# A change to a kernel

A Trainium2 kernel in raw Bass. Each change is traced through the code before it is run; then its result is given, and at the end why.

## The inputs

From the reference program:

~~~python
D_MODEL = 1024
BATCH = 1
SEQ = 1024
DEPTH = 2
N_A = DEPTH // 2
N_B = DEPTH - N_A
RET_HEADS = 4
RET_QK_DIM = D_MODEL // RET_HEADS
RET_V_DIM = 2 * D_MODEL // RET_HEADS
RET_CHUNK = 128
ROPE_BASE = 10000.0
RET_IN_WIDTH = 2 * RET_HEADS * RET_QK_DIM + 2 * RET_HEADS * RET_V_DIM
FOX_HEADS = 16
FOX_HEAD_DIM = D_MODEL // FOX_HEADS
Q_BLOCK = 128
FORGET_BIAS_CENTER = 2.0
D_FF = 4 * D_MODEL
EPS = 1e-6
MAX_POS_OFFSET = 4096
kernel_name = "yoco_retention_forgetting_attention_adaln"
_drawn_inputs = setup_inputs
def setup_inputs(seed: int = 0) -> dict:
    key = jax.random.key(seed)
    ks = jax.random.split(key, 24)
    f32 = jnp.float32
    D = D_MODEL
    def w(k, shape, fan_in, s=1.0):
        return jax.random.normal(k, shape, f32) * (s * fan_in ** -0.5)
    def gain(k, shape):
        return 1.0 + 0.02 * jax.random.normal(k, shape, f32)
    x = jax.random.normal(ks[0], (BATCH, SEQ, D), f32)
    c = jax.random.normal(ks[1], (BATCH, D), f32)
    offset = jax.random.randint(ks[2], (BATCH, 1), 0, MAX_POS_OFFSET, dtype=jnp.int32)
    positions = offset + jnp.arange(SEQ, dtype=jnp.int32)[None, :]
    return {
        "x": x,
        "c": c,
        "positions": positions,
        "norm_mix_gain": gain(ks[3], (DEPTH, D)),
        "norm_mlp_gain": gain(ks[4], (DEPTH, D)),
        "w_ada": w(ks[5], (DEPTH, D, 6 * D), D, 0.5),
        "b_ada": 0.02 * jax.random.normal(ks[6], (DEPTH, 6 * D), f32),
        "w_mlp_in": w(ks[7], (DEPTH, D, D_FF), D),
        "w_mlp_out": w(ks[8], (DEPTH, D_FF, D), D_FF),
        "ret_w_in": w(ks[9], (N_A, D, RET_IN_WIDTH), D),
        "ret_norm_gain": gain(ks[10], (N_A, RET_HEADS, RET_V_DIM)),
        "ret_w_out": w(ks[11], (N_A, RET_HEADS * RET_V_DIM, D), RET_HEADS * RET_V_DIM),
        "kv_norm_gain": gain(ks[12], (D,)),
        "kv_w_ada": w(ks[13], (D, 2 * D), D, 0.5),
        "kv_b_ada": 0.02 * jax.random.normal(ks[14], (2 * D,), f32),
        "kv_w": w(ks[15], (D, 2 * D + FOX_HEADS), D),
        "forget_bias": FORGET_BIAS_CENTER + 0.1 * jax.random.normal(ks[16], (FOX_HEADS,), f32),
        "k_norm_gain": gain(ks[17], (FOX_HEAD_DIM,)),
        "fox_w_in": w(ks[18], (N_B, D, 2 * D), D),
        "q_norm_gain": gain(ks[19], (N_B, FOX_HEAD_DIM)),
        "fox_w_out": w(ks[20], (N_B, D, D), D),
    }
def setup_inputs(seed=0):
    import zlib
    import numpy as np
    out = dict(_drawn_inputs(seed))
    spreads = {}
    factors = {'norm_mix_gain': 7.494,
     'norm_mlp_gain': 4.746,
     'ret_norm_gain': 8.0,
     'kv_norm_gain': 31.413,
     'kv_b_ada': 8.0,
     'forget_bias': 8.0,
     'k_norm_gain': 32.922,
     'q_norm_gain': 32.906}
    for name, (base, spread) in spreads.items():
        noise = np.random.default_rng([zlib.crc32(name.encode()), seed]).standard_normal(out[name].shape)
        drawn = base * np.exp(spread * noise) if base else spread * noise
        out[name] = __import__('jax').numpy.asarray(drawn.astype(out[name].dtype))
    for name, factor in factors.items():
        out[name] = (out[name] * factor).astype(out[name].dtype)
    return out
~~~

## The kernel

This version passes the check below. Parts that the changes do not touch are left out, as marked.

~~~python
from contextlib import ExitStack
import numpy as np
import concourse.bass as bass
from concourse import mybir
ALU = mybir.AluOpType
ACT = mybir.ActivationFunctionType
AX = mybir.AxisListType
F32 = mybir.dt.float32
F32R = mybir.dt.float32r
BF16 = mybir.dt.bfloat16
I32 = mybir.dt.int32
P = 128
D = 1024
S = 1024
KT = D // P
HALF = 512
# ... lines 17 to 21 left out
FOX_HEADS = 16
# ... lines 23 to 27 left out
W_MLP0 = 32
W_FK, W_FV = 64, 68
W_FQ, W_OG = 72, 76
W_FOX = 80
W_MLP1 = 84
# ... lines 33 to 39 stand in the diff
class Tally:
    def __init__(self, sem):
        self.sem, self.n, self.run = sem, 0, 0
    def add(self, ins):
        ins.then_inc(self.sem, 1)
# ... lines 45 to 55 left out
def build(nc, x, vec_a, vec_b, forget_bias, positions, w_ada, kv_w_ada, w_mlp_in, w_mlp_out, ret_w_in,
          ret_w_out, kv_w, fox_w_in, fox_w_out, ret_decay, out):
    with ExitStack() as ctx:
        def sem(name):
            return ctx.enter_context(nc.semaphore(name))
        def sb(name, shape, dt=F32):
            return ctx.enter_context(nc.sbuf_tensor(name, shape, dt))
        def region(nbytes, *layouts):
            base, sets = nc.sbuf_base, []
            for layout in layouts:
                with ExitStack() as scope:
                    sets.append([scope.enter_context(nc.sbuf_tensor(n, s, d)) for n, s, d in layout])
                    assert nc.sbuf_base - base <= nbytes + 64, (layout[0][0], nc.sbuf_base - base)
# ... lines 69 to 81 stand in the diff
            [("z_hi", [P, 4, S], F32R), ("z_lo", [P, 4, S], F32R)],
            [("stage", [P, 6, S], F32), ("cosT", [P, S], F32), ("sinT", [P, S], F32)],
            [("under_stage", [P, 6, S], F32), ("wf_hi", [P, KT, P], F32R), ("wf_lo", [P, KT, P], F32R)])
        w_raw = sb("w_raw", [P, 2, 2048])
        w_hi = sb("w_hi", [P, 2, 2048], F32R)
        w_lo = sb("w_lo", [P, 2, 2048], F32R)
        misc = sb("misc", [P, 5, S])
        rstd = sb("rstd", [P, S])
# ... lines 90 to 96 stand in the diff
        rows_b = sb("rows_b", [67, P])
        ada = sb("ada", [P, 112])
        bias_a = sb("bias_a", [P, 112])
        vec = sb("vec", [P, 67])
        c_act = sb("c_act", [P, KT])
# ... lines 102 to 107 stand in the diff
        sq_out = misc[:, 0:2, :]
        ada_raw = misc[:, 0:2, :]
        ada_acc = misc[:, 2, :]
        y_ret = misc[:, 0:2, :].rearrange("p a (b n) -> p (a b) n", n=HALF)
# ... lines 112 to 121 stand in the diff
        bank = [ps[:, b // 2, b % 2, :] for b in range(8)]
        ada_ps = bank[6]
        stat_ps = pair[0]
        def scratch(name, shape):
            return nc.dram_tensor(name, shape, F32, kind="Internal").ap()
        qk_s = scratch("qk_s", (16, P, S))
        g_s = scratch("g_s", (16, P, S))
        v_s = scratch("v_s", (S, 2 * D))
        fk_s = scratch("fk_s", (8, P, S))
# ... lines 131 to 137 stand in the diff
        w_loaded = [sem(f"w_loaded{i}") for i in range(2)]
        ada_loaded = [sem(f"ada_loaded{i}") for i in range(2)]
        hi_done, lo_done = sem("hi_done"), sem("lo_done")
        w_begun = sem("w_begun")
        a_full, a_free = sem("a_full"), sem("a_free")
        d_full, d_free = sem("d_full"), sem("d_free")
        sq_ready, sq_used, stat_full = sem("sq_ready"), sem("sq_used"), sem("stat_full")
        var_ready, rstd_done = sem("var_ready"), sem("rstd_done")
        xn_ready, h_done, h_hi_done, h_lo_done = (
            sem("xn_ready"), sem("h_done"), sem("h_hi_done"), sem("h_lo_done"))
        dve_step, act_step = sem("dve_step"), sem("act_step")
        vec_ps, vec_sb, c_done, mod_done = sem("vec_ps"), sem("vec_sb"), sem("c_done"), sem("mod_done")
        ada_acc_done, ada_ps_done, ada_read = sem("ada_acc_done"), sem("ada_ps_done"), sem("ada_read")
        angle_ready, trig_done = sem("angle_ready"), sem("trig_done")
        rot_done = sem("rot_done")
        t_full, t_copied = sem("t_full"), sem("t_copied")
        hsq_ready, hsum_full = sem("hsq_ready"), sem("hsum_full")
        hvar_ready, hrstd_done = sem("hvar_ready"), sem("hrstd_done")
        hn_done = sem("hn_done")
        z_ready, z_hi_done, z_lo_done = sem("z_ready"), sem("z_hi_done"), sem("z_lo_done")
        ret_loaded, ret_g_loaded, att_done = sem("ret_loaded"), sem("ret_g_loaded"), sem("att_done")
        score_full, score_done = sem("score_full"), sem("score_done")
        y_full, y_copied, y_squared, y_used = sem("y_full"), sem("y_copied"), sem("y_squared"), sem("y_used")
        ysq_used, yvar_full, yvar_ready, yrstd_done = (
# ... lines 162 to 178 stand in the diff
            return t[:, slot, k * 256 + u * P:k * 256 + (u + 1) * P]
        def out_part(t, slot, m, k):
            return t[:, slot, k * 512 + m * P:k * 512 + (m + 1) * P]
        xin = [stage[:, t, :] for t in range(6)] + [cosT[:], sinT[:]]
        def squared(a):
            return misc[:, 0:2, :] if a else stage[:, 4:6, :]
# ... lines 185 to 187 left out
        def _(sp):
# ... lines 189 to 191 left out
            def load_pair(p, slot, src, first=False):
                if not first:
                    sp.wait_ge(lo_done, p - 1)
                dst = w_raw[:, slot, :].rearrange("p (k m) -> p k m", k=src.shape[1])
                sp.dma_start(dst, src).then_inc(w_loaded[slot], 16)
            def in_pair(w, col):
                return in_w(w)[:, :, bass.ds(col, 256)]
            def out_pair(w, row, j):
                rows = w[bass.ds(row, 512), :].rearrange("(k p) n -> p k n", p=P)
# ... lines 201 to 250 left out
        def _(pool):
# ... lines 252 to 264 left out
            def wait_run(waited, value):
                pool.wait_ge(const_ready, 3)
                pool.wait_ge(waited, value)
# ... lines 268 to 270 left out
            def v_tiles(dst, unit):
                return dst.rearrange("(b p) n -> p b n", p=P)[:, :, bass.ds(unit * P, P)]
# ... lines 273 to 299 left out
            def load_head(h):
                def tiles(src, first, n):
                    return src[bass.ds(first, n)].rearrange("a p n -> p a n")
                pool.dma_start(rq[:], tiles(qk_s, h * 2, 2)).then_inc(ret_loaded, 16)
                pool.dma_start(rk[:], tiles(qk_s, h * 2 + 8, 2)).then_inc(ret_loaded, 16)
# ... lines 305 to 320 left out
            with pool.Fori(0, 2) as i:
                for j in range(4):
                    spill(j, fk_s[bass.ds(i * 4 + j, 1)].rearrange("a p n -> p (a n)"),
                          hn_done, i * 4 + (j + 3))
            with pool.Fori(0, 2) as i:
# ... lines 326 to 376 stand in the diff
        def _(act):
            step = Tally(act_step)
            def prep(p, slot, first=False):
                act.wait_ge(w_loaded[slot], (p // 2) * 16 + 16 if isinstance(p, int) else p * 8 + (16 - 8 * slot))
                if not first:
                    act.wait_ge(w_begun, p)
                nc.scalar.activation(w_hi[:, slot, :], w_raw[:, slot, :], ACT.Copy).then_inc(hi_done, 1)
# ... lines 384 to 390 left out
            def root(a):
                act.wait_ge(stat_full, a + 1)
                nc.scalar.activation(rstd[:], stat_ps, ACT.Ln, bias=EPS).then_inc(var_ready, 1)
                act.wait_ge(var_ready, a + 1)
                nc.scalar.activation(rstd[:], rstd[:], ACT.Exp, scale=-0.5).then_inc(rstd_done, 1)
# ... lines 396 to 438 left out
            with act.Fori(0, RET_HEADS) as h:
                def y_out(hf):
# ... lines 441 to 443 left out
                    for v in range(VT):
                        nc.scalar.activation(y_ret[:, v, :], bank[v], ACT.Copy).then_inc(y_copied, 1)
# ... lines 446 to 454 left out
                    nc.scalar.activation(rstd_ret, rstd_ret, ACT.Exp, scale=-0.5).then_inc(yrstd_done, 1)
                    for v in range(VT):
                        act.wait_ge(z_ready, h * 8 + (4 * hf + v + 1))
                        nc.scalar.activation(z_hi[:, v, hf * HALF:(hf + 1) * HALF], z_ret[:, v % 2, :], ACT.Copy)\
                          .then_inc(z_hi_done, 1)
                y_out(0)
# ... lines 461 to 473 stand in the diff
                        nc.scalar.activation(z_hi[:, j, :], relu_out[:, j % 2, :], ACT.Square)\
                          .then_inc(z_hi_done, 1)
                    prep(s * 4 + (w_base + 3), 1)
                    if not fin:
                        prep(s * 4 + (w_base + 4), 0)
                with act.Fori(0, trips) as s:
                    slice_(s)
                if last:
                    slice_(trips, fin=True)
# ... lines 483 to 489 stand in the diff
                    act.wait_ge(stage_dma[j], i * 16 + slot_base)
                    nc.scalar.activation(stage[:, j, :], pair[(a_base + j) % 2], ACT.Copy).then_inc(a_free, 1)
                def head_squares(i, j):
                    act.wait_ge(a_free, i * 4 + (a_base + j + 1))
                    act.wait_ge(hn_done, i * 4 + (u_base + j + 1))
                    nc.scalar.activation(stage[:, T_SLOT + j % 2, :], stage[:, j, :], ACT.Square)\
                      .then_inc(hsq_ready, 1)
                def head_root(i, j):
                    t = stage[:, T_SLOT + j % 2, :]
                    act.wait_ge(hsum_full, i * 4 + (u_base + j + 1))
                    nc.scalar.activation(t, pair[2 + j % 2], ACT.Ln, bias=EPS).then_inc(hvar_ready, 1)
                    act.wait_ge(hvar_ready, i * 4 + (u_base + j + 1))
                    nc.scalar.activation(t, t, ACT.Exp, scale=-0.5).then_inc(hrstd_done, 1)
# ... lines 503 to 523 left out
            nc.scalar.activation(wf_hi[:, :, 0:FOX_HEADS], wf_raw[:], ACT.Copy).then_inc(wf_hi_done, 1)
            act.wait_ge(a_full, A_FF + 1)
            nc.scalar.activation(misc[0:FOX_HEADS, 0, :], pair[A_FF % 2][0:FOX_HEADS, :], ACT.Identity,
                                 bias=f_bias[:, 0:1]).then_inc(a_free, 1)
# ... lines 528 to 531 left out
            nc.scalar.activation(misc[0:FOX_HEADS, 1, :], misc[0:FOX_HEADS, 1, :], ACT.Ln, bias=1.0)\
              .then_inc(f_ln, 1)
            act.wait_ge(a_full, A_FQ)
            h_high(3, ADA1)
            for j in range(2):
# ... lines 537 to 569 stand in the diff
        @block.vector
        def _(dve):
            step = Tally(dve_step)
            TT, TS, STT = nc.vector.tensor_tensor, nc.vector.tensor_scalar, nc.vector.scalar_tensor_tensor
            def chain(ins):
# ... lines 575 to 580 left out
            def ada_tile(chunk, k):
                dve.wait_ge(ada_loaded[k % 2], chunk * 64 + (16 * (k // 2) + 16))
                if k == 0:
                    ins = TS(ada_acc, ada_raw[:, 0, :], c_act[:, 0:1], None, ALU.mult)
                else:
                    dve.wait_ge(ada_acc_done, chunk * 8 + k)
                    ins = STT(out=ada_acc, in0=ada_raw[:, k % 2, :], scalar=c_act[:, k:k + 1], in1=ada_acc,
                              op0=ALU.mult, op1=ALU.add)
                ins.then_inc(ada_acc_done, 1)
            def ada_columns(chunk):
                dve.wait_ge(ada_ps_done, chunk + 1)
                cols = bass.ds(chunk * 8, 8)
                TT(ada[:, cols], ada_ps[:, 0:8], bias_a[:, cols], ALU.add).then_inc(ada_read, 1)
# ... lines 594 to 698 left out
            with dve.Fori(0, RET_HEADS) as h:
# ... lines 700 to 706 left out
                def z(hf, v):
                    cols = slice(hf * HALF, (hf + 1) * HALF)
# ... lines 709 to 718 left out
                def z_low(hf, v):
                    cols = slice(hf * HALF, (hf + 1) * HALF)
                    n = h * 8 + (4 * hf + v + 1)
                    dve.wait_ge(z_hi_done, n)
                    TT(z_lo[:, v, cols], z_ret[:, v % 2, :], z_hi[:, v, cols].bitcast(F32), ALU.subtract)\
                        .then_inc(z_lo_done, 1)
# ... lines 725 to 736 left out
                z_low(1, 3)
                for m in range(8):
                    if m == 0:
                        prep(h * 2 + (W_RET + 1), 1)
                    if m == 4:
# ... lines 742 to 752 stand in the diff
                        if j % 2 == 0:
                            prep(s * 4 + (w_base + j // 2 + 1), (j // 2 + 1) % 2)
                        dve.wait_ge(a_free, s * 4 + (a_base + j + 1))
                        dve.wait_ge(z_lo_done, s * 4 + (z_base + j - 1))
                        TT(sq_out[:, j % 2, :], relu_out[:, j % 2, :], relu_out[:, j % 2, :], ALU.mult)\
                            .then_inc(z_ready, 1)
                        low(j)
                    for m in range(8):
                        if m == 0:
                            prep(s * 4 + (w_base + 3), 1)
                        if m == 4 and not fin:
                            prep(s * 4 + (w_base + 4), 0)
                        add_job(s * 8 + d_base, m, gate)
                with dve.Fori(0, trips) as s:
                    slice_(s)
                if last:
                    slice_(trips, fin=True)
            def norm(a, b, scale_at, gain_at):
                modulation(b, scale_at, gain_at)
                if a is not None:
# ... lines 773 to 779 stand in the diff
                    STT(out=stage[:, j, :], in0=stage[:, j, :], scalar=vec[:, gain_at:gain_at + 1],
                        in1=stage[:, T_SLOT + j % 2, :], op0=ALU.mult, op1=ALU.mult).then_inc(hn_done, 1)
                with dve.Fori(0, trips) as i:
                    prep(i * 2 + (w_base + 1), 1)
                    prep(i * 2 + (w_base + 2), 0)
# ... lines 785 to 801 left out
            TT(wf_lo[:, :, 0:H16], wf_raw[:], wf_hi[:, :, 0:H16].bitcast(F32), ALU.subtract).then_inc(wf_lo_done, 1)
            f_val, f_soft, f_one, f_sum = (misc[0:H16, n, :] for n in (0, 1, 2, 3))
            dve.wait_ge(a_free, A_FF + 1)
            STT(out=f_soft, in0=f_val, scalar=-1.0, in1=f_val, op0=ALU.mult, op1=ALU.max).then_inc(f_abs, 1)
# ... lines 806 to 808 left out
            nc.vector.tensor_tensor_scan(f_val, f_one, f_soft, 0.0, ALU.mult, ALU.add).then_inc(f_cum, 1)
            dve.wait_ge(f_cum, 1)
            TS(f_soft, f_val, -1.0, None, ALU.mult).then_inc(f_cum, 1)
            for j in range(4):
                dve.wait_ge(stage_dma[j], E_FV)
            norm(None, 3, ADA1 + 8, MIX0_G + 8)
            chain(TS(vec[:, QG:QG + 1], vec[:, QG:QG + 1], float(FOX_DH) ** -0.5, None, ALU.mult))
            for j in range(2):
                dve.wait_ge(stage_dma[T_SLOT + j], T_FQ)
            head_norms(2, W_FQ, A_FQ, 8, QG)
            with dve.Fori(0, 2) as i:
                for j in (0, 2):
                    prep(i * 2 + (W_OG + j // 2 + 1), (j // 2 + 1) % 2)
            with dve.Fori(0, 2) as g:
                with dve.Fori(0, 2) as pp:
                    for par in range(2):
# ... lines 825 to 858 stand in the diff
                    if m == 4:
# ... lines 860 to 866 stand in the diff
            def split_product(outs, hi, lo, b_hi, b_lo, k, last_k, begin, end):
                first, last = k == 0, k == last_k
                for hf in range(2):
                    cols = slice(hf * HALF, (hf + 1) * HALF)
                    m = MM(outs[hf], hi, b_hi[:, k, cols], start=first, stop=False)
# ... lines 872 to 874 left out
                for hf in range(2):
                    cols = slice(hf * HALF, (hf + 1) * HALF)
# ... lines 877 to 879 left out
            def in_unit(p, slot, u, a_job, a_par, h_ready=None):
                if u == 0:
                    pe.wait_ge(lo_done, p + 1)
                pe.wait_ge(a_free, a_job - 1)
                outs = (bank[2 * a_par], bank[2 * a_par + 1])
                for k in range(KT):
                    if h_ready is not None:
# ... lines 887 to 900 stand in the diff
                for n, src in enumerate((rstd[:], squared(a)[:, 0, :], squared(a)[:, 1, :])):
                    if n == 0:
                        pe.wait_ge(sq_used, 5 * a + 5)
                    else:
                        pe.wait_ge(sq_ready, 8 * a + 6 + n)
                    for hf in range(2):
                        cols = slice(hf * HALF, (hf + 1) * HALF)
# ... lines 908 to 919 left out
            nc.tensor.transpose(bank[7][:, 0:112], rows_a[:], ident[0:112, 0:112]).then_inc(vec_ps, 1)
            nc.tensor.transpose(bank[7][:, 128:195], rows_b[:], ident[0:67, 0:67]).then_inc(vec_ps, 1)
# ... lines 922 to 939 left out
            def in_two_units(p, slot, a_job, a_par, h_ready):
                pe.wait_ge(lo_done, p + 1)
                for k in range(KT):
                    pe.wait_ge(h_lo_done, h_ready + k + 1)
                    for u in range(2):
                        par = (a_par + u) % 2
# ... lines 946 to 980 left out
            with pe.Fori(0, RET_HEADS) as h:
# ... lines 982 to 991 left out
                def value(n):
# ... lines 993 to 996 left out
                    last = n in (3, NB - 1)
# ... lines 998 to 1017 left out
                def half_job(m, hf):
                    out_bank = bank[4 + 2 * m + hf]
                    cols = slice(hf * HALF, (hf + 1) * HALF)
# ... lines 1021 to 1039 left out
            def mlp(trips, w_base, a_base, d_base, z_base, h_ready):
                with pe.Fori(0, trips) as s:
                    in_two_units(s * 4 + w_base, 0, s * 4 + a_base, a_base % 2, h_ready)
                    for j in (2, 3):
                        in_unit(s * 4 + (w_base + 1), 1, j % 2, s * 4 + (a_base + j), (a_base + j) % 2)
                    for m in range(8):
                        out_job(s * 4 + (w_base + 2 + m // 4), m // 4, m, s * 8 + d_base, s * 4 + z_base)
            norm_sums(1)
            mlp(8, W_MLP0, A_MLP0, D_MLP0, Z_MLP0, 8)
            def head_sums(u, j):
# ... lines 1050 to 1052 left out
                for hf in range(2):
                    cols = slice(hf * HALF, (hf + 1) * HALF)
# ... lines 1055 to 1069 left out
                in_body(i, W_OG, A_OG, 24)
            pe.wait_ge(a_free, A_MLP1)
            pe.wait_ge(hvar_ready, 16)
            with pe.Fori(0, 2) as g:
                with pe.Fori(0, 2) as pp:
# ... lines 1075 to 1126 stand in the diff
                pe.wait_ge(a_free, A_OUT + t - 1)
                for f in range(KT):
                    if t == 0:
                        pe.wait_ge(d_free, D_END - 8 + f + 2)
                    m = nc.tensor.transpose(pair[(A_OUT + t) % 2][:, f * P:(f + 1) * P], xT[:, f, t * P:(t + 1) * P],
                                            ident[:])
                m.then_inc(a_full, 1)
def kernel(x, c, positions, norm_mix_gain, norm_mlp_gain, w_ada, b_ada, w_mlp_in, w_mlp_out, ret_w_in,
# ... lines 1135 to 1143 left out
    def rows(a):
# ... lines 1145 to 1166 left out
~~~

## The check

Each version is built for the chip and then run in the instruction-level simulator with its race detector on. The run must end, and the outputs must be finite and agree with the reference within bounds. A version can fail by a data race, a semaphore race, a deadlock, NaN or inf, wrong values, a read of memory that it has not written, or a refusal by the build. The simulator fills memory that was never written with NaN and refuses most reads of bytes that still belong to an earlier tile.

## Change 1, to the kernel above

~~~diff
--- before.py
+++ after.py
@@ -33,7 +33,8 @@
 A_QK, A_V, A_G, A_MLP0 = 8, 24, 40, 56
 A_FK, A_FV, A_FF, A_FQ, A_OG, A_MLP1, A_OUT = 88, 96, 104, 105, 113, 121, 153
 D_RET, D_MLP0, D_FOX, D_MLP1, D_END = 0, 32, 96, 112, 176
-Z_RET, Z_MLP0, Z_FOX, Z_MLP1 = 0, 32, 64, 72
+Z_RET, Z_MLP0, Z_FOX, Z_MLP1 = 0, 32, 64, 80
+ZR_MLP1 = 64
 E_QK, E_V, E_G, E_FK, E_FV, E_FQ, E_OG = 16, 80, 80, 144, 176, 176, 208
 T_V, T_FK, T_FV, T_FQ = 16, 144, 144, 208
 ADA0, ADA1, ADAKV = 0, 48, 96
@@ -69,13 +70,13 @@
             sb(f"region_of_{layouts[0][0][0]}", [P, nbytes // 4])
             return sets
         xT = sb("xT", [P, KT, S])
-        (h_hi, h_lo), (rq, rk, rv, rg, rdec, rs), (fq, fk, fv, fog, pt1), (out_stage,) = region(
+        (h_hi, h_lo), (rq, rk, rv, rg, rdec, rs), (fq, fk, fv, fog, pt1, probs_short), (out_stage,) = region(
             64 * 1024,
             [("h_hi", [P, KT, S], F32R), ("h_lo", [P, KT, S], F32R)],
             [("rq", [P, 2, S], F32), ("rk", [P, 2, S], F32), ("rv", [P, 8, RET_DV], F32),
              ("rg", [P, VT, S], F32), ("rdec", [P, S], F32), ("rs", [P, 2, HALF], F32)],
-            [("fq", [P, 2, 2, S], F32), ("fk", [P, 2, 2, S], F32), ("fv", [P, 2, 8, 192], F32),
-             ("fog", [P, S], F32), ("pt1", [P, 8, HALF], F32)],
+            [("fq", [P, 2, 2, S], F32), ("fk", [P, 2, 2, S], F32), ("fv", [P, 2, 8, P], F32),
+             ("fog", [P, S], F32), ("pt1", [P, 8, HALF], F32), ("probs_short", [P, 2, HALF], F32)],
             [("out_stage", [P, 8, S], F32)])
         (z_hi, z_lo), (stage, cosT, sinT), (_, wf_hi, wf_lo) = region(
             32 * 1024,
@@ -90,7 +91,7 @@
         ident = sb("ident", [P, P])
         mean_all = sb("mean_all", [P, P])
         mean_head = sb("mean_head", [P, P])
-        one_col = sb("one_col", [P, 2])
+        one_col = sb("one_col", [P, 1])
         ident_b = sb("ident_b", [P, P], BF16)
         mask_b = sb("mask_b", [P, P], BF16)
         rows_a = sb("rows_a", [112, P])
@@ -102,6 +103,8 @@
         mod = sb("mod", [P, 5, KT])
         gain_now = sb("gain_now", [P, VT])
         neg_max = sb("neg_max", [P, 4])
+        row_sum = sb("row_sum", [P, 4])
+        inv_sum = sb("inv_sum", [P, 4])
         f_bias = sb("f_bias", [FOX_HEADS, 1])
         wf_raw = sb("wf_raw", [P, KT, FOX_HEADS])
         relu_out = misc[:, 2:4, :]
@@ -112,10 +115,9 @@
         y_sq = misc[:, 2, :].rearrange("p (b n) -> p b n", n=HALF)
         z_ret = misc[:, 3, :].rearrange("p (b n) -> p b n", n=HALF)
         rstd_ret = misc[:, 4, 0:HALF]
-        probs = misc[:, 0:2, :]
+        probs_long = misc[:, 0:2, :]
         pt0 = misc[:, 2:4, :].rearrange("p a (b n) -> p (a b) n", n=HALF)
         y_fox = misc[:, 4, :]
-        inv_sum = rstd[:, 0:HALF]
         MIX0_G, MLP_G, KV_G, RET_G, C_AT, KG, QG, FREQ = 0, 16, 32, 40, 56, 64, 65, 66
         ps = ctx.enter_context(nc.psum_tensor("ps", [P, 4, 2, HALF], F32))
         pair = [ps[:, b, :, :].rearrange("p a n -> p (a n)") for b in range(4)]
@@ -131,7 +133,7 @@
         fq_s = scratch("fq_s", (8, P, S))
         og_s = scratch("og_s", (8, P, S))
         fv_s = scratch("fv_s", (S, D))
-        fc_s = scratch("fc_s", (2, FOX_HEADS, S))
+        fc_s = scratch("fc_s", (2, FOX_HEADS, 2, S))
         const_step, const_ready = sem("const_step"), sem("const_ready")
         small_loaded, pos_loaded, wf_loaded = sem("small_loaded"), sem("pos_loaded"), sem("wf_loaded")
         stage_dma = [sem(f"stage_dma{i}") for i in range(8)]
@@ -162,17 +164,27 @@
             sem("ysq_used"), sem("yvar_full"), sem("yvar_ready"), sem("yrstd_done"))
         wf_hi_done, wf_lo_done, wf_zero = sem("wf_hi_done"), sem("wf_lo_done"), sem("wf_zero")
         f_z, f_abs, f_ln, f_cum, f_saved = sem("f_z"), sem("f_abs"), sem("f_ln"), sem("f_cum"), sem("f_saved")
-        aug_ones = sem("aug_ones")
-        fox_loaded = [sem(f"fox_loaded{i}") for i in range(2)]
-        og_loaded, og_used = sem("og_loaded"), sem("og_used")
-        logit_full, max_done, exp_done = sem("logit_full"), sem("max_done"), sem("exp_done")
+        fox_qk_loaded = [sem(f"fox_qk_loaded{i}") for i in range(2)]
+        fox_v_loaded = [sem(f"fox_v_loaded{i}") for i in range(2)]
+        og_loaded = sem("og_loaded")
+        logit_full = [sem("short_logit_full"), sem("long_logit_full")]
+        max_done, exp_done = sem("max_done"), sem("exp_done")
         pt_full, pt_copied = sem("pt_full"), sem("pt_copied")
         pv_full, pv_read = sem("pv_full"), sem("pv_read")
-        inv_done = sem("inv_done")
+        inv_done, norm_done = sem("inv_done"), sem("norm_done")
         out_done = sem("out_done")
         blocks = [(hf, b, max(P * b, HALF * hf), HALF * (hf + 1) - max(P * b, HALF * hf))
                   for hf in range(2) for b in range(4 * hf + 4)]
         NB = len(blocks)
+        fox_steps = [st for r in range(4) for st in ((0, r), (1, 4 + r))] + \
+                    [st for r in range(4) for st in ((1, r), (0, 4 + r))]
+        fox_values = [(0, 0, 7), (1, 1, 4), (1, 0, 7), (0, 1, 4)]
+        def logit_ps(n):
+            return bank[6] if n % 2 == 0 else pair[n // 2 % 2]
+        def pt_ps(n):
+            return bank[5] if n % 2 == 0 else pair[2]
+        def probs(n):
+            return (probs_short if n % 2 == 0 else probs_long)[:, n // 2 % 2, :]
         def in_w(w):
             return w.rearrange("(k p) n -> p k n", p=P)
         def in_part(t, slot, u, k):
@@ -326,51 +338,49 @@
                 for j in range(4):
                     spill_v(T_SLOT + j % 2, v_tiles(fv_s, i * 4 + j), i * 4 + (16 + j + 1))
             pool.wait_ge(f_cum, 2)
-            pool.dma_start(fc_s[0], misc[0:FOX_HEADS, 0, :]).then_inc(f_saved, 16)
-            pool.dma_start(fc_s[1], misc[0:FOX_HEADS, 1, :]).then_inc(f_saved, 16)
+            for side, rows in enumerate(((0, 2), (2, 1))):
+                for n, row in enumerate(rows):
+                    pool.dma_start(fc_s[side, :, n, :], misc[0:FOX_HEADS, row, :]).then_inc(f_saved, 16)
             with pool.Fori(0, 2) as i:
                 for j in range(4):
                     spill(j, fq_s[bass.ds(i * 4 + j, 1)].rearrange("a p n -> p (a n)"),
                           hn_done, i * 4 + (8 + j + 3))
+            for j in range(4):
+                pool.wait_ge(stage_dma[j], E_OG)
             with pool.Fori(0, 2) as i:
                 for j in range(4):
                     spill(j, og_s[bass.ds(i * 4 + j, 1)].rearrange("a p n -> p (a n)"),
                           a_free, i * 4 + (A_OG + j + 1))
-            for j in range(4):
-                pool.wait_ge(stage_dma[j], E_OG + 32)
             for j in range(2):
                 pool.wait_ge(stage_dma[T_SLOT + j], T_FQ)
-            pool.wait_ge(f_saved, 32)
-            nc.gpsimd.memset(fq[64:66, :, :, :], 1.0).then_inc(aug_ones, 1)
-            pool.wait_ge(aug_ones, 1)
-            nc.gpsimd.memset(fk[64:66, :, :, :], 1.0).then_inc(aug_ones, 1)
-            pool.wait_ge(aug_ones, 2)
-            nc.gpsimd.memset(fv[:, :, :, 64:128], 1.0).then_inc(aug_ones, 1)
-            pool.wait_ge(aug_ones, 3)
+            pool.wait_ge(f_saved, 64)
+            pool.wait_ge(a_full, A_MLP1)
             def load_fox(pr, par):
                 for hd in range(2):
                     def head_rows(src):
                         return src[bass.ds(pr, 1), 64 * hd:64 * hd + 64, :].rearrange("a p n -> p (a n)")
-                    done = fox_loaded[par]
+                    def gate_rows(side):
+                        return fc_s[side, bass.ds(pr * 2 + hd, 1), :, :].rearrange("a r n -> (a r) n")
+                    done = fox_qk_loaded[par]
                     pool.dma_start(fq[0:64, par, hd, :], head_rows(fq_s)).then_inc(done, 16)
                     pool.dma_start(fk[0:64, par, hd, :], head_rows(fk_s)).then_inc(done, 16)
-                    pool.dma_start(fq[64:65, par, hd, :], fc_s[0, bass.ds(pr * 2 + hd, 1), :]).then_inc(done, 16)
-                    pool.dma_start(fk[65:66, par, hd, :], fc_s[1, bass.ds(pr * 2 + hd, 1), :]).then_inc(done, 16)
-                    pool.dma_start(fv[:, par, :, 128 * hd:128 * hd + 64],
-                                   fv_s.rearrange("(b p) n -> p b n", p=P)[:, :, bass.ds(pr * P + 64 * hd, 64)])\
-                        .then_inc(done, 16)
+                    pool.dma_start(fq[64:66, par, hd, :], gate_rows(0)).then_inc(done, 16)
+                    pool.dma_start(fk[64:66, par, hd, :], gate_rows(1)).then_inc(done, 16)
+                pool.dma_start(fv[:, par, :, :], v_tiles(fv_s, pr)).then_inc(fox_v_loaded[par], 16)
             def load_og(pr):
                 pool.dma_start(fog[:], og_s[bass.ds(pr, 1)].rearrange("a p n -> p (a n)")).then_inc(og_loaded, 16)
             load_fox(0, 0)
+            load_fox(1, 1)
+            for j in range(4):
+                pool.wait_ge(stage_dma[j], E_OG + 32)
             load_og(0)
-            load_fox(1, 1)
             with pool.Fori(0, 3) as i:
                 for par in range(2):
-                    wait_run(og_used, i * 2 + (par + 1))
-                    load_og(i * 2 + (par + 1))
+                    wait_run(pv_read, i * 8 + (par * 4 + 6))
+                    load_og(i + i + (par + 1))
                     wait_run(pv_full, i * 8 + (par * 4 + 4))
                     load_fox(i * 2 + (par + 2), par)
-            pool.wait_ge(og_used, 7)
+            pool.wait_ge(pv_read, 30)
             load_og(7)
             sum_squares(3)
         @block.scalar
@@ -461,13 +471,13 @@
                 y_out(1)
                 prep(h * 2 + (W_RET + 1), 1)
                 prep(h * 2 + (W_RET + 2), 0)
-            def mlp(trips_from, trips, w_base, a_base, z_base, last=False):
+            def mlp(trips, w_base, a_base, ready_base, last=False):
                 def slice_(s, fin=False):
                     for j in range(4):
                         if j % 2 == 0:
                             prep(s * 4 + (w_base + j // 2 + 1), (j // 2 + 1) % 2)
                         act.wait_ge(a_full, s * 4 + (a_base + j + 1))
-                        act.wait_ge(z_ready, s * 4 + (z_base + j - 1))
+                        act.wait_ge(z_ready, s * 4 + (ready_base + j - 1))
                         nc.scalar.activation(relu_out[:, j % 2, :], pair[(a_base + j) % 2], ACT.Relu)\
                           .then_inc(a_free, 1)
                         act.wait_ge(a_free, s * 4 + (a_base + j + 1))
@@ -483,7 +493,7 @@
             squares(1, lambda k: (d_free, D_MLP0 - 8 + k + 2))
             root(1)
             h_high(1, ADA0 + 24)
-            mlp(0, 8, W_MLP0, A_MLP0, Z_MLP0)
+            mlp(8, W_MLP0, A_MLP0, Z_MLP0)
             def head_norm_phase(trips, w_base, a_base, slot_base, u_base):
                 def evac_head(i, j):
                     act.wait_ge(a_full, i * 4 + (a_base + j + 1))
@@ -537,33 +547,37 @@
                 act.wait_ge(stage_dma[T_SLOT + j], T_FQ)
             head_norm_phase(2, W_FQ, A_FQ, E_FQ, 8)
             in_phase(2, W_OG, A_OG, E_OG, 16, ACT.Sigmoid)
-            def pt_copy(pr16, st):
-                i = st % 8
-                dst = (pt0 if i < 4 else pt1)[:, 0:i + 1, (i % 4) * P:(i % 4 + 1) * P]
-                act.wait_ge(pt_full, pr16 + (st + 1))
-                nc.scalar.activation(dst, pair[2].rearrange("p (b n) -> p b n", n=P)[:, 0:i + 1, :], ACT.Copy)\
+            def pt_copy(pr16, n):
+                blk = fox_steps[n][1]
+                dst = (pt0, pt1)[blk // 4][:, 0:blk + 1, (blk % 4) * P:(blk % 4 + 1) * P]
+                act.wait_ge(pt_full, pr16 + (n + 1))
+                nc.scalar.activation(dst, pt_ps(n).rearrange("p (b n) -> p b n", n=P)[:, 0:blk + 1, :], ACT.Copy)\
                   .then_inc(pt_copied, 1)
             with act.Fori(0, 2) as g:
                 with act.Fori(0, 2) as pp:
                     for par in range(2):
                         pr16 = g * 64 + pp * 32 + par * 16
-                        for st in range(16):
-                            w = P * (st % 8 + 1)
-                            act.wait_ge(max_done, pr16 + (st + 1))
-                            nc.scalar.activation(probs[:, st % 2, 0:w], pair[st % 2][:, 0:w], ACT.Exp,
-                                                 bias=neg_max[:, st % 4:st % 4 + 1]).then_inc(exp_done, 1)
-                            if st:
-                                pt_copy(pr16, st - 1)
+                        for n in range(16):
+                            w = P * (fox_steps[n][1] + 1)
+                            act.wait_ge(max_done, pr16 + (n + 1))
+                            nc.scalar.activation(probs(n)[:, 0:w], logit_ps(n)[:, 0:w], ACT.Exp,
+                                                 bias=neg_max[:, n % 4:n % 4 + 1],
+                                                 accum_out=row_sum[:, n % 4:n % 4 + 1]).then_inc(exp_done, 1)
+                            if n:
+                                pt_copy(pr16, n - 1)
                         pt_copy(pr16, 15)
-                        act.wait_ge(z_ready, g * 4 + pp * 2 + (Z_FOX + par + 1))
-                        nc.scalar.activation(z_hi[:, bass.ds(pp * 2 + par, 1), :].rearrange("p a n -> p (a n)"),
-                                             y_fox, ACT.Copy).then_inc(z_hi_done, 1)
+                        for hf in range(2):
+                            act.wait_ge(pv_read, g * 16 + pp * 8 + (4 * par + hf + 5))
+                            nc.scalar.activation(
+                                z_hi[:, bass.ds(pp * 2 + par, 1), hf * HALF:(hf + 1) * HALF]
+                                .rearrange("p a n -> p (a n)"),
+                                y_fox[:, hf * HALF:(hf + 1) * HALF], ACT.Copy).then_inc(z_hi_done, 1)
                 prep(g * 2 + (W_FOX + 1), 1)
                 prep(g * 2 + (W_FOX + 2), 0)
             squares(3, lambda k: (d_free, D_MLP1 - 8 + k + 2))
             root(3)
             h_high(4, ADA1 + 24)
-            mlp(0, 7, W_MLP1, A_MLP1, Z_MLP1, last=True)
+            mlp(7, W_MLP1, A_MLP1, ZR_MLP1, last=True)
             for t in range(8):
                 act.wait_ge(a_full, A_OUT + t + 1)
                 nc.scalar.activation(out_stage[:, t, :], pair[(A_OUT + t) % 2], ACT.Copy).then_inc(a_free, 1)
@@ -742,11 +756,11 @@
                         prep(h * 2 + (W_RET + 2), 0)
                     add_job(h * 8, m, ADA0 + 16)
             step.end(RET_HEADS)
-            def mlp(trips, w_base, a_base, d_base, z_base, gate, last=False):
+            def mlp(trips, w_base, a_base, d_base, z_base, ready_base, gate, last=False):
                 def slice_(s, fin=False):
                     def low(j):
                         dve.wait_ge(z_hi_done, s * 4 + (z_base + j + 1))
-                        dve.wait_ge(z_ready, s * 4 + (z_base + j + 1))
+                        dve.wait_ge(z_ready, s * 4 + (ready_base + j + 1))
                         TT(z_lo[:, j, :], sq_out[:, j % 2, :], z_hi[:, j, :].bitcast(F32), ALU.subtract)\
                             .then_inc(z_lo_done, 1)
                     for j in range(4):
@@ -773,7 +787,7 @@
                     dve.wait_ge(rstd_done, a + 1)
                 normed(b)
             norm(1, 1, ADA0 + 32, MLP_G)
-            mlp(8, W_MLP0, A_MLP0, D_MLP0, Z_MLP0, ADA0 + 40)
+            mlp(8, W_MLP0, A_MLP0, D_MLP0, Z_MLP0, Z_MLP0, ADA0 + 40)
             def head_norms(trips, w_base, a_base, u_base, gain_at):
                 def apply(u, j):
                     dve.wait_ge(hrstd_done, u + (j + 1))
@@ -825,34 +839,47 @@
                         pr16 = g * 64 + pp * 32 + par * 16
                         pr4 = g * 16 + pp * 8 + par * 4
                         pr = g * 4 + pp * 2 + par
-                        def y_norm(n):
-                            hd, grp = n // 2, n % 2
-                            mine = slice(64 * hd, 64 * hd + 64)
-                            other = slice(64 - 64 * hd, 128 - 64 * hd)
-                            src = bank[6 + n % 2]
+                        def row_max(n):
+                            dve.wait_ge(logit_full[n % 2], pr * 8 + (n // 2 + 1))
+                            w = P * (fox_steps[n][1] + 1)
+                            nc.vector.tensor_reduce(neg_max[:, n % 4:n % 4 + 1], logit_ps(n)[:, 0:w],
+                                                    AX.X, ALU.max, negate=True).then_inc(max_done, 1)
+                        def scale_probs(n):
+                            dve.wait_ge(exp_done, pr16 + (n + 1))
+                            w = P * (fox_steps[n][1] + 1)
+                            inv = inv_sum[:, n % 4:n % 4 + 1]
+                            nc.vector.reciprocal(inv, row_sum[:, n % 4:n % 4 + 1]).then_inc(inv_done, 1)
+                            dve.wait_ge(inv_done, pr16 + (n + 1))
+                            TS(probs(n)[:, 0:w], probs(n)[:, 0:w], inv, None, ALU.mult).then_inc(norm_done, 1)
+                        def y_gate(n):
+                            hd, grp, src = fox_values[n]
+                            mine, cols = slice(64 * hd, 64 * hd + 64), slice(grp * HALF, (grp + 1) * HALF)
                             dve.wait_ge(pv_full, pr4 + (n + 1))
-                            nc.vector.reciprocal(inv_sum[mine, :], src[other, :]).then_inc(inv_done, 1)
-                            dve.wait_ge(inv_done, pr4 + (n + 1))
-                            TT(y_fox[mine, grp * HALF:(grp + 1) * HALF], src[mine, :], inv_sum[mine, :], ALU.mult)\
-                                .then_inc(pv_read, 1)
-                        for st in range(16):
-                            w = P * (st % 8 + 1)
-                            dve.wait_ge(logit_full, pr16 + (st + 1))
-                            nc.vector.tensor_reduce(neg_max[:, st % 4:st % 4 + 1], pair[st % 2][:, 0:w],
-                                                    AX.X, ALU.max, negate=True).then_inc(max_done, 1)
-                            if st in (6, 10, 14):
-                                y_norm(st // 4 - 1)
-                        y_norm(3)
-                        dve.wait_ge(pv_read, pr4 + 6)
-                        dve.wait_ge(og_loaded, pr * 16 + 16)
-                        TT(y_fox, y_fox, fog[:], ALU.mult).then_inc(z_ready, 1)
-                        dve.wait_ge(z_ready, pr + (Z_FOX + 1))
-                        nc.vector.memset(one_col[:, 1:2], 1.0).then_inc(og_used, 1)
-                        dve.wait_ge(z_hi_done, pr + (Z_FOX + 1))
-                        kt = bass.ds(pp * 2 + par, 1)
-                        TT(z_lo[:, kt, :].rearrange("p a n -> p (a n)"), y_fox,
-                           z_hi[:, kt, :].rearrange("p a n -> p (a n)").bitcast(F32), ALU.subtract)\
-                            .then_inc(z_lo_done, 1)
+                            ins = TT(y_fox[mine, cols], bank[src][mine, :], fog[mine, cols], ALU.mult)
+                            ins.then_inc(pv_read, 1)
+                        def z_half(hf):
+                            dve.wait_ge(pv_read, pr4 + (5 + hf))
+                            dve.wait_ge(z_hi_done, pr * 2 + (Z_FOX + hf + 1))
+                            kt, cols = bass.ds(pp * 2 + par, 1), slice(hf * HALF, (hf + 1) * HALF)
+                            TT(z_lo[:, kt, cols].rearrange("p a n -> p (a n)"), y_fox[:, cols],
+                               z_hi[:, kt, cols].rearrange("p a n -> p (a n)").bitcast(F32), ALU.subtract)\
+                                .then_inc(z_lo_done, 1)
+                        row_max(0)
+                        for n in range(16):
+                            if n == 9:
+                                scale_probs(n)
+                                dve.wait_ge(og_loaded, pr * 16 + 16)
+                                y_gate(0)
+                                y_gate(1)
+                                row_max(n + 1)
+                            elif n < 15:
+                                row_max(n + 1)
+                                scale_probs(n)
+                        scale_probs(15)
+                        y_gate(2)
+                        z_half(0)
+                        y_gate(3)
+                        z_half(1)
                 for m in range(8):
                     if m == 0:
                         prep(g * 2 + (W_FOX + 1), 1)
@@ -860,7 +887,7 @@
                         prep(g * 2 + (W_FOX + 2), 0)
                     add_job(g * 8 + D_FOX, m, ADA1 + 16)
             norm(3, 4, ADA1 + 32, MLP_G + 8)
-            mlp(7, W_MLP1, A_MLP1, D_MLP1, Z_MLP1, ADA1 + 40, last=True)
+            mlp(7, W_MLP1, A_MLP1, D_MLP1, Z_MLP1, ZR_MLP1, ADA1 + 40, last=True)
         @block.tensor
         def _(pe):
             MM = nc.tensor.matmul
@@ -887,14 +914,14 @@
                         pe.wait_ge(h_lo_done, h_ready + k + 1)
                     split_product(outs, in_part(w_hi, slot, u, k), in_part(w_lo, slot, u, k), h_hi, h_lo, k,
                                   KT - 1, w_begun if (u == 0 and k == 0) else None, a_full)
-            def out_job(p, slot, m, d_job, z_count=None):
+            def out_job(p, slot, m, d_job, z_count=None, z_parts=1):
                 if m % 4 == 0:
                     pe.wait_ge(lo_done, p + 1)
                 pe.wait_ge(d_free, d_job + m)
                 outs = (bank[4 + 2 * (m % 2)], bank[5 + 2 * (m % 2)])
                 for k in range(4):
                     if m == 0 and z_count is not None:
-                        pe.wait_ge(z_lo_done, z_count + (k + 1))
+                        pe.wait_ge(z_lo_done, z_count + (k + 1) * z_parts)
                     split_product(outs, out_part(w_hi, slot, m % 4, k), out_part(w_lo, slot, m % 4, k), z_hi, z_lo,
                                   k, 3, w_begun if (m % 4 == 0 and k == 0) else None, d_full)
             def norm_sums(a):
@@ -1075,52 +1102,64 @@
                     for par in range(2):
                         pr16 = g * 64 + pp * 32 + par * 16
                         pr4 = g * 16 + pp * 8 + par * 4
-                        pe.wait_ge(aug_ones, 3)
                         pe.wait_ge(d_free, g * 8 + (D_FOX + 1))
-                        pe.wait_ge(fox_loaded[par], g * 320 + pp * 160 + 160)
-                        def logits(st):
-                            hd, i = st // 8, st % 8
+                        pe.wait_ge(fox_qk_loaded[par], g * 256 + pp * 128 + 128)
+                        def logits(n):
+                            hd, i = fox_steps[n]
                             w = P * (i + 1)
-                            if st >= 2:
-                                pe.wait_ge(exp_done, pr16 + (st - 1))
+                            last = n - 2 if n % 2 == 0 else n - 4
+                            if last >= 0:
+                                pe.wait_ge(exp_done, pr16 + (last + 1))
+                            dst = logit_ps(n)
                             q = fq[0:66, par, hd, i * P:(i + 1) * P]
                             if w > HALF:
-                                MM(bank[2 * (st % 2)], q, fk[0:66, par, hd, 0:HALF], start=True, stop=True)
+                                MM(dst[:, 0:HALF], q, fk[0:66, par, hd, 0:HALF], start=True, stop=True)
                             c0 = HALF * (i // 4)
-                            MM(pair[st % 2][:, c0:w], q, fk[0:66, par, hd, c0:w], start=True, stop=False)
-                            MM(pair[st % 2][:, w - P:w], ident_b[:], mask_b[:], start=False, stop=True)\
-                                .then_inc(logit_full, 1)
-                        def transposes(st):
-                            pe.wait_ge(exp_done, pr16 + (st + 1))
-                            if st >= 1:
-                                pe.wait_ge(pt_copied, pr16 + st)
-                            for b in range(st % 8 + 1):
-                                m = nc.tensor.transpose(pair[2][:, b * P:(b + 1) * P],
-                                                        probs[:, st % 2, b * P:(b + 1) * P], ident[:])
+                            MM(dst[:, c0:w], q, fk[0:66, par, hd, c0:w], start=True, stop=False)
+                            MM(dst[:, w - P:w], ident_b[:], mask_b[:], start=False, stop=True)\
+                                .then_inc(logit_full[n % 2], 1)
+                        def transposes(n):
+                            pe.wait_ge(norm_done, pr16 + (n + 1))
+                            if n:
+                                pe.wait_ge(pt_copied, pr16 + n)
+                            if n in (1, 9):
+                                pe.wait_ge(pv_read, pr4 + (2 if n == 1 else 4))
+                            for b in range(fox_steps[n][1] + 1):
+                                m = nc.tensor.transpose(pt_ps(n)[:, b * P:(b + 1) * P],
+                                                        probs(n)[:, b * P:(b + 1) * P], ident[:])
                             m.then_inc(pt_full, 1)
                         def values(n):
-                            hd, grp = n // 2, n % 2
-                            pe.wait_ge(pt_copied, pr16 + (4 * n + 4))
+                            hd, grp, dst = fox_values[n]
+                            if n % 2 == 0:
+                                pe.wait_ge(fox_v_loaded[par], g * 32 + pp * 16 + 16)
+                            pe.wait_ge(pt_copied, pr16 + (7 if n == 0 else 8 if n == 1 else 15 if n == 2 else 16))
                             pe.wait_ge(pv_read, pr4 + (n + 1))
                             pt = (pt0, pt1)[grp]
                             nb = 4 * grp + 4
                             for b in range(nb):
                                 c = max(0, P * (b - 4 * grp))
-                                m = MM(bank[6 + n % 2][:, c:HALF], fv[:, par, b, 64 * hd:64 * hd + P], pt[:, b, c:HALF],
+                                m = MM(bank[dst][:, c:HALF], fv[:, par, b, :], pt[:, b, c:HALF],
                                        start=b == 0, stop=b == nb - 1)
                             m.then_inc(pv_full, 1)
                         logits(0)
                         logits(1)
-                        for st in range(16):
-                            transposes(st)
-                            if st + 2 < 16:
-                                logits(st + 2)
-                            if st in (4, 8, 12):
-                                values(st // 4 - 1)
-                        pe.wait_ge(pt_copied, pr16 + 16)
+                        logits(3)
+                        for rnd in range(8):
+                            short, long = 2 * rnd, 2 * rnd + 1
+                            transposes(short)
+                            if rnd < 7:
+                                logits(short + 2)
+                            transposes(long)
+                            if rnd < 6:
+                                logits(long + 4)
+                            if rnd == 3:
+                                values(0)
+                                values(1)
+                        values(2)
                         values(3)
+                pe.wait_ge(pv_read, g * 16 + 18)
                 for m in range(8):
-                    out_job(g * 2 + (W_FOX + m // 4), m // 4, m, g * 8 + D_FOX, g * 4 + Z_FOX)
+                    out_job(g * 2 + (W_FOX + m // 4), m // 4, m, g * 8 + D_FOX, g * 8 + Z_FOX, 2)
             norm_sums(3)
             mlp(8, W_MLP1, A_MLP1, D_MLP1, Z_MLP1, 32)
             for t in range(8):
~~~

### Trace

1. Hunks in order.
 - Constants: `Z_MLP1` 72→80, new `ZR_MLP1 = 64`.
 - 64 KiB region: `fv` narrows to `[P, 2, 8, P]`, `probs_short` is added.
 - `one_col` loses a column; `row_sum` and `inv_sum` `[P, 4]` are new; `probs` becomes `probs_long`; the alias of `rstd` goes.
 - `fc_s` gains a dimension of 2.
 - Semaphores: split `fox_*_loaded`, split `logit_full`, new `norm_done`; `aug_ones` and `og_used` go. Tables `fox_steps`, `fox_values` are added.
 - Pool: four `fc_s` saves, memsets removed, waits moved, `load_og` gated by `pv_read`.
 - ACT: Exp with `accum_out`, new `pt_copy`, `z_hi` in halves, mlp signature.
 - DVE: `row_max`, `scale_probs`, `y_gate`, `z_half`, mlp signature.
 - PE: `logits`, `transposes`, `values`, `z_parts`, a `pv_read` wait before the out jobs.

2. Space. Region: fq 16384 + fk 16384 + fv 8192 + fog 4096 + pt1 16384 + probs_short 4096 = 65536, within the assert. Outside: xT 32768, regions 98304, weights 49152, misc 20480, rstd 4096 = 204800. The printed small tensors were about 4984 bytes, giving 209784 against about 212992 usable. The change adds 32 and drops 4 bytes plus padding, so it fits over the printed tensors.

3. Counters. `z_hi_done` and `z_lo_done` stand at 64 before fox; 8 pairs × 2 halves give 80 = `Z_MLP1`. Fox no longer increments `z_ready`, so it stays 64 = `ZR_MLP1`. ACT's mlp uses only `z_ready`, DVE gets both bases, PE uses 80. MLP0 passes 32 twice. `out_job` for g=1 waits 72 + 2(k+1): 74 to 80, exactly the halves written.

4. Step order. Even n: (0,0..3) at n=0,2,4,6, then (1,0..3) at 8..14. Odd n: (1,4..7) at 1..7, then (0,4..7) at 9..15. `values(0)` is head 0, group 0, needing copies 0,2,4,6: wait 7. `values(1)` needs copy 7: 8. `values(2)` needs copy 14: 15. `values(3)`: 16. All match.

5. Logit banks. Even n uses bank 6 with at most 512 columns; odd n alternates banks 0-1 and 2-3. `logits(8)` waits `exp_done` for n=6; `logits(9)` waits for n=5. At a new pair there is no wait, but PE has passed `norm_done` for n=15, which follows every exp. First use is covered by `a_free` A_MLP1, `hvar_ready` 16 and `d_free`. The bank is not reopened early.

6. Do bank 4's two uses collide? Odd transposes write banks 4-5, and `values(1)` and `values(3)` write bank 4. The base of `pv_read` is set in left-out lines; the old self-wait `pr4 + 6` after four increments implies 2. `values(1)` waits for all eight copies; `transposes(9)` waits `pr4 + 4`, so gates 0 and 1 have read. `transposes(1)` waits `pr4 + 2`, the whole previous pair. Even transposes use bank 5 alone, serialized by `pt_copied`. Before the out jobs, `g*16 + 18` is 2+16. The Trainium skill's PSUM page makes two engines on one bank and quadrant an error; these waits keep them apart.

7. Could `transposes(9)` deadlock with the gates? DVE reaches gates 0 and 1 after `scale_probs(9)`, which needs exp(9). `logits(9)` was issued in round 2 after `transposes(5)`, and `row_max(9)` runs at n=8. PE issues `values(1)` in round 3, needing copy 7; ACT does that after exp(8), whose logits were issued before `transposes(7)`. Then `transposes(8)` needs only `scale_probs(8)`, and `logits(10)` precedes `transposes(9)`. No cycle. At the end `logits(14)` comes in round 6 and `logits(15)` in round 5; `row_max(15)` is at n=14.

8. Slots of `probs`. exp(n+4) reuses the slot of n. Its logits are issued on PE after `transposes(n)` (odd) or `transposes(n+2)` (even), and matmuls complete in program order, so the old slot is read. `row_sum` slot n is read by a reciprocal that DVE itself waits for through `inv_done` before later maxima. `inv_sum` gets the same wait before TS, which matters since the Trainium skill's vector page says consecutive DVE instructions do not make a read-after-write safe. `neg_max` is rewritten only after `scale_probs(n+2)`. These close.

9. pt buffers. `pt_copy(8)` overwrites pt0 while `values(0)` may read it? It waits `pt_full` 9, and `transposes(8)` follows both values on PE. Closed. Columns read for block b start at P*(b-4*grp), all written.

10. Arithmetic. Partitions of the logits are queries, so `row_sum` is each softmax denominator; scaling before the transpose equals the old division. `values` takes 128 columns of both heads and `y_gate` reads `mine`. Augmentation: q rows (F, 1) against k rows (1, -F), same product as before. `tensor_tensor_scan` with mult/add uses `f_one`, row 2, as ones.

11. Is row 2 intact when saved? Its memset, and the scratch of `normed`, are in left-out lines. Later printed writers (`pt_copy`) follow `fox_qk_loaded`, itself behind `f_saved` 64. Nothing printed overwrites row 2 earlier.

12. Pool loads. `stage_dma[j]` ≥ E_OG=208 covers the fk and fq spills (144+32+32); T_FQ covers fv. `a_full` 121 means every read of `h_hi`/`h_lo` by PE is over before fq lands. `z_hi` aliases `stage`: the og spills must finish first; `load_og(0)` follows E_OG+32, and gates wait `og_loaded`, so z_hi comes later. Counts: 8 DMAs × 16 = 128 per pair, wait g*256+pp*128+128; v 16 per pair. Full totals are used, and the next load on a parity follows `pv_full` 4. og: `pv_read` 6 for pair 0, 30 for pair 6.

13. Halves. Gates 0 and 2 form half 0: `pr4 + 5`. Half 1: `pr4 + 6`. The next pair's `y_gate` comes after `z_half(1)` waited for ACT's copies. Out job g=0 reads z before g=1 values are issued, so g=1 overwrites are ordered. Merging a size-1 dimension with unequal stride already occurs in `head_rows`.

14. Operands. `y_gate` has one PSUM and one SBUF input, at equal start partitions; `accum_out` is an output that ScalarE offers. `one_col` column 1 has no printed reader left.

15. Weighing: no printed line breaks. The riskiest new access is `transposes(9)` into bank 4, closed by `pe.wait_ge(pv_read, pr4 + (2 if n == 1 else 4))`; the residual doubt is row 2 of `misc` in hidden lines. The forecast is a pass.

Verdict before the run: it passes the check (chance of passing: 82 in 100).

### Result

The version passed the check.

## Why change 1 passed

A near version failed with a data race:

~~~text
RaceCondition: Single-core race (core 0)
READ(z_hi) without proper synchronization with prior op WRITE(z_hi) which is Activation instruction #631, but this READ is only synchronized with Activation instructions through #630.
Prior Instruction I-2369 : ACT Activation out=[dt.float32r@z_hi_set:R[Activation_tmp_2367][[4096, 128], [1, 512]]] in=[dt.float32@misc_set+4608:[[5120, 128], [1, 512]], 0, 1, 0] func=ActivationFunctionType.Copy  update:S[z_hi_done]++1
[cut]
~~~

From that version to this one:

~~~diff
--- before.py
+++ after.py
@@ -915,5 +915,5 @@
                     split_product(outs, in_part(w_hi, slot, u, k), in_part(w_lo, slot, u, k), h_hi, h_lo, k,
                                   KT - 1, w_begun if (u == 0 and k == 0) else None, a_full)
-            def out_job(p, slot, m, d_job, z_count=None):
+            def out_job(p, slot, m, d_job, z_count=None, z_parts=1):
                 if m % 4 == 0:
                     pe.wait_ge(lo_done, p + 1)
@@ -922,5 +922,5 @@
                 for k in range(4):
                     if m == 0 and z_count is not None:
-                        pe.wait_ge(z_lo_done, z_count + (k + 1))
+                        pe.wait_ge(z_lo_done, z_count + (k + 1) * z_parts)
                     split_product(outs, out_part(w_hi, slot, m % 4, k), out_part(w_lo, slot, m % 4, k), z_hi, z_lo,
                                   k, 3, w_begun if (m % 4 == 0 and k == 0) else None, d_full)
@@ -1160,5 +1160,5 @@
                 pe.wait_ge(pv_read, g * 16 + 18)
                 for m in range(8):
-                    out_job(g * 2 + (W_FOX + m // 4), m // 4, m, g * 8 + D_FOX)
+                    out_job(g * 2 + (W_FOX + m // 4), m // 4, m, g * 8 + D_FOX, g * 8 + Z_FOX, 2)
             norm_sums(3)
             mlp(8, W_MLP1, A_MLP1, D_MLP1, Z_MLP1, 32)
~~~

The fragile place is the out jobs' read of `z_hi` and `z_lo` after the fox pairs. `pe.wait_ge(pv_read, g * 16 + 18)` proves that the fourth pair's last `y_gate` has finished. ACT's second-half copy waits for the same event, so that wait does not order it before PE's read.

The line that does is `pe.wait_ge(z_lo_done, z_count + (k + 1) * z_parts)`. With `g * 8 + Z_FOX` and 2 it waits for 66, 68, 70, 72, then 74, 76, 78, 80. Each pair gives two increments, and `z_half` waits for `z_hi_done` before writing `z_lo`, so `z_lo_done` covers both tensors.

The near version called `out_job` without `z_count`, so the wait was skipped. Its message names a Copy into `z_hi` from `misc_set+4608`. That is 4*1024+512, the second half of `y_fox`. The unsynchronized READ is likely PE's first out-job matmuls, with #630 the half-0 copy: DVE runs `z_half(0)` before `y_gate(3)`, so `pv_read` covers that copy but not #631. The rule comes from the message: a read must be synchronized with the prior write.

On a chip. No chip run of this version is shown, and a pass in the simulator leaves that open.

The trace in hindsight. The forecast was right. Step 3 decided it: g=1 waits for 74 to 80, "exactly the halves written"; recounted, g=0 waits for 66 to 72. Step 3 left unsaid that `z_half` waits for `z_hi_done`, which is why `z_lo_done` protects `z_hi` too, and step 6 counted `pv_read` 18 without noting that this does not cover the last copy.

Step 15 ranked bank 4 as riskiest; the near run shows the z handoff failing once its wait is gone.

Step 6 inferred the base of 2 for `pv_read`, which is set in left-out lines, and step 11's intact row 2 of `misc` rested on them. Step 2's space total covers printed tensors only. The pass settles these doubts for the checker.

To carry over. When a producer signal is split into halves, recount the consumer's wait per part and check that it follows the final copies. A wait on an earlier stage, such as the PSUM read that feeds those copies, does not cover them.
